# A change to a kernel

A Trainium2 kernel in raw Bass. Each change is traced through the code before it is run; then its result is given, and at the end why.

## The inputs

From the reference program:

~~~python
D_MODEL = 1024
BATCH = 1
SEQ = 1024
DEPTH = 2
GRID_W = 64
EPS = 1e-6
A_HEADS = 8
A_HEAD_DIM = D_MODEL // 16
A_WIDTH = A_HEADS * A_HEAD_DIM
CONV_WIDTH = 3
B_GROUPS = 4
B_GROUP_DIM = D_MODEL // 8
B_WIDTH = B_GROUPS * B_GROUP_DIM
EVEN_IN = 4 * A_WIDTH + 2 * B_WIDTH
EVEN_MIX = A_WIDTH + B_WIDTH
HEAD_DIM = 128
N_HEADS = D_MODEL // HEAD_DIM
N_KV_HEADS = N_HEADS // 4
Q_WIDTH = N_HEADS * HEAD_DIM
KV_WIDTH = N_KV_HEADS * HEAD_DIM
ODD_IN = 2 * Q_WIDTH + 2 * KV_WIDTH
ROPE_THETA = 10000.0
Q_BLOCK = 128
N_EVEN = (DEPTH + 1) // 2
N_ODD = DEPTH // 2
DEPTH_2 = 1
D_MIX = 2 * D_MODEL
D_POOL = D_MIX // 2
D_MLSTM = D_MIX - D_POOL
POOL_WINDOWS = (2, 4, 8, 16)
N_POOL_GROUPS = len(POOL_WINDOWS)
POOL_GROUP_DIM = D_POOL // N_POOL_GROUPS
N_HEADS_2 = 4
HEAD_DIM_2 = D_MLSTM // N_HEADS_2
QKV_BLOCK = 4
N_QKV_BLOCKS = D_MLSTM // QKV_BLOCK
CONV_WIDTH_2 = 5
CHUNK = 128
N_DIRS = 2
NEG_INF = -1e30
_drawn_inputs = setup_inputs
def setup_inputs(seed=0):
    out = dict(first_inputs(seed))
    for name, value in second_inputs(seed + 1).items():
        if name != "x":
            out[name + "_2"] = value
    return out
def setup_inputs(seed=0):
    import zlib
    import numpy as np
    out = dict(_drawn_inputs(seed))
    spreads = {}
    factors = {'norm_odd': 8.0, 'q_gain': 8.0, 'k_gain': 8.0, 'conv_b_2': 4.996}
    for name, (base, spread) in spreads.items():
        noise = np.random.default_rng([zlib.crc32(name.encode()), seed]).standard_normal(out[name].shape)
        drawn = base * np.exp(spread * noise) if base else spread * noise
        out[name] = __import__('jax').numpy.asarray(drawn.astype(out[name].dtype))
    for name, factor in factors.items():
        out[name] = (out[name] * factor).astype(out[name].dtype)
    return out
~~~

## The kernel

This version passes the check below. Parts that the changes do not touch are left out, as marked.

~~~python
from contextlib import ExitStack
import numpy as np
import concourse.bass as bass
from concourse import mybir
P = 128
S = 1024
D = 1024
KT = D // P
HALF = 512
EPS = 1e-6
F32 = mybir.dt.float32
F32R = mybir.dt.float32r
# ... lines 13 to 21 left out
SCORE_SCALE = float(P) ** -0.5
# ... lines 23 to 70 left out
    half, cols = block_slot(block_index(u) + k // QUAD)
# ... lines 72 to 102 left out
    def link(instruction, semaphore=None):
        semaphore = step if semaphore is None else semaphore
        instruction.then_inc(semaphore, 1)
        count[id(semaphore)] = count.get(id(semaphore), 0) + 1
        eng.wait_ge(semaphore, count[id(semaphore)])
# ... lines 108 to 111 left out
def build(nc, x_t, weight_units, channel_params, ident_in, dft_d, dft_s, rope, edge, block_mask,
          qkv_blocks, gate_w, gate_b, pool_w, out):
    ctx = ExitStack()
    with ctx:
# ... lines 116 to 145 left out
        eps_col = keep("eps_col", [P, 1])
        eps2_col = keep("eps2_col", [P, 1])
        ln_ahead = keep("ln_ahead", [P, 1])
# ... lines 149 to 333 left out
        rstd_f = keep("rstd_f", [P, S])
        sq_f = keep("sq_f", [P, 2, S])
        acc_f = keep("acc_f", [P, S])
        pair = [ctx.enter_context(nc.psum_tensor(f"pair{i}", [P, S], F32)) for i in range(2)]
        aux = ctx.enter_context(nc.psum_tensor("aux", [P, 4 * HALF], F32))
# ... lines 339 to 355 left out
        sq_ready, stat_done, rstd_ready = sem("sq_ready"), sem("stat_done"), sem("rstd_ready")
        acc_ready = sem("acc_ready")
# ... lines 358 to 412 left out
        out_made = sem("out_made")
        pool_out = sem("pool_out")
        factor = aux[:, 3 * HALF:4 * HALF]
# ... lines 416 to 532 left out
        def _(sp):
# ... lines 534 to 620 left out
            sp.wait_ge(rstd_ready, 4)
# ... lines 622 to 771 left out
            sp.dma_start(rstd_f[:, :], r_dram).then_inc(r_loaded, 16)
# ... lines 773 to 797 left out
        def _(pool):
# ... lines 799 to 855 left out
                    src = w_raw[:, (u + 1) % RAW, HALF:S]
                else:
                    pool.wait_ge(w_loaded[u % RAW], 16 * (u // RAW + 1))
                    src = w_raw[:, u % RAW, 0:HALF] if name == "P1" else w_raw[:, u % RAW, HALF:S]
                if at < 4:
                    pool.wait_ge(unit_done, FAST - 1 + half)
                else:
                    pool.wait_ge(product_done, at - 2 if at - RING_STEP in (0, 1, 2) else at - 3)
                pool.tensor_copy(hi, src).then_inc(w_hi_done, 1)
                if name not in SUM_OF:
                    pool.wait_ge(w_hi_done, FAST + at + 1)
                    pool.tensor_tensor(lo, src, hi, ALU.subtract).then_inc(block_made, 1)
            for u in range(2, FAST):
                split(u)
            block(0, "P1")
            for q in range(PAIRS):
                if q >= 1:
                    block(q, "P1")
                    block(q - 1, "P4")
                block(q, "P5")
                block(q, "P6")
                block(q, "P2")
                block(q, "P7")
                block(q, "P3")
            block(PAIRS - 1, "P4")
            def block2(p, name):
                s, i = SECOND[p], ORDER2.index(name)
                half, cols = slot_of(p, name)
                hi, lo = w_hi[:, half, cols], w_lo[:, half, cols]
                if name in LOW_ORDER2:
                    pool.wait_ge(sum_made, 4 * PAIRS + 4 * p + SUM_OF[name] + 1)
                    src = w_sum[:, SUM_OF[name] % 3, :]
                elif name == "P4":
                    pool.wait_ge(w_loaded[(s + 1) % RAW], 16 * ((s + 1) // RAW + 1))
                    src = w_raw[:, (s + 1) % RAW, HALF:S]
                else:
                    pool.wait_ge(w_loaded[s % RAW], 16 * (s // RAW + 1))
                    src = w_raw[:, s % RAW, 0:HALF] if name == "P1" else w_raw[:, s % RAW, HALF:S]
                pool.wait_ge(*block_read[block_index(s) + i - 4])
                pool.tensor_copy(hi, src).then_inc(w_hi_done, 1)
                if name not in LOW_ORDER2:
                    pool.wait_ge(w_hi_done, cast_at(p, name))
                    pool.tensor_tensor(lo, src, hi, ALU.subtract).then_inc(block_made if name == "P1" else w_split, 1)
            for u in range(BASE[1], BASE[5]):
                if u in SECOND:
                    for name in ORDER2:
                        block2(SECOND.index(u), name)
                        if SECOND.index(u) == LAST_MZ and name == "P2":
                            mask(0)
                elif not in_pair(u):
                    split(u)
            for u in range(BASE[5], BASE[5] + 2):
                split(u)
            def scaled(h, n, d):
                c = n if d == 0 else CH - 1 - n
                cols = slice(c * P, (c + 1) * P)
                if n in (1, CH // 2):
                    half = n // (CH // 2)
                    pool.wait_ge(gr_loaded[half], 16 * NDIR * (h + 1))
                if n >= 3:
                    pool.wait_ge(ab_done, sums_before(h, n - 2, d) + 1)
                elif h >= 1:
                    pool.wait_ge(ab_done, sums_before(h - 1, CH - n, d) + 1)
                pool.tensor_tensor(cq[:, n % 2, d, :, :], c_rows[:, 2 * h:2 * h + 2, cols],
                                   g_rep[:, d, cols].unsqueeze(1).broadcast_to([P, 2, P]),
                                   ALU.mult).then_inc(cq_ready, 1)
            pool.wait_ge(m_done, 1)
            for h in range(MH):
                pool.wait_ge(row_in[h], ROW_IN[h])
                if h >= 1 and h + 1 < MH:
                    mask(h + 1)
                for n in range(1, CH):
                    for d in range(NDIR):
                        scaled(h, n, d)
                    if h == 0 and n == 2:
                        mask(1)
            for u in range(BASE[5] + 2, UNITS):
                if u in SECOND:
                    for name in ORDER2:
                        block2(SECOND.index(u), name)
                elif not in_pair(u):
                    split(u)
            pool.wait_ge(copied, LAST_COPY)
            pool.wait_ge(rstd_ready, 7)
            for k in POOL_LAST:
                pool.tensor_tensor(xf[:, k, HALF:S], xf[:, k, HALF:S], rstd_f[:, HALF:S], ALU.mult).then_inc(pool_out, 1)
        @block.tensor
        def _(pe):
            def unit(u, job, hi, lo, layer, kt0=0, wait_operand=False, first=True, last=True, slots=None, read=None, between=None,
                     beside=None):
                pe.wait_ge(w_split, plain(u + 1))
                if first and job >= 2:
                    pe.wait_ge(pair_free[bank(job)], job // 2)
                for k in range(KT):
                    if wait_operand:
                        pe.wait_ge(op_ready, OP0[layer] + kt0 + k + 1)
                    mm = unit_tile(u, job, hi, lo, k, kt0, first, last, slots)
                    if k == KT - 1:
                        mm.then_inc(unit_done, 1)
                    elif read is not None:
                        mm.then_inc(read, 1)
                    if between is not None and k == KT // 2 - 1:
                        between()
                    if beside is not None:
                        beside(k)
            def unit_tile(u, job, hi, lo, k, kt0=0, first=True, last=True, slots=None):
                acc = space(job)
                khi = slots[kt0 + k] if slots else kt0 + k
                klo = LO_SLOT[kt0 + k] if slots else kt0 + k
                wh = weight_tile(w_hi, u, k)
                wl = weight_tile(w_lo, u, k)
                for n, (w, x, kx) in enumerate(((wh, hi, khi), (wh, lo, klo), (wl, hi, khi))):
                    for half in range(2):
                        cols = slice(half * HALF, (half + 1) * HALF)
                        mm = pe.matmul(acc[:, cols], w, x[:, kx, cols],
                                       start=(first and k == 0 and n == 0),
                                       stop=(last and k == KT - 1 and n == 2))
                return mm
            def high_products(u, k, hi, slot, acc=None, first=True):
                acc = pair[bank(u)] if acc is None else acc
                for w in (w_hi, w_lo):
                    for half in range(2):
                        cols = slice(half * HALF, (half + 1) * HALF)
                        pe.matmul(acc[:, cols], weight_tile(w, u, k), hi[:, slot, cols],
                                  start=(first and k == 0 and w is w_hi), stop=False)
            def low_products(u, k, lo, last, acc=None, kt0=0):
                acc = pair[bank(u)] if acc is None else acc
                for half in range(2):
                    cols = slice(half * HALF, (half + 1) * HALF)
                    mm = pe.matmul(acc[:, cols], weight_tile(w_hi, u, k), lo[:, kt0 + k, cols],
                                   start=False, stop=(last and k == KT - 1))
                return mm
            def first_pair(u, layer, hi, lo, slots=tuple(range(KT)), last=True, free=None, between=None, begun=0,
                           acc=None, ahead=KT // 2):
                pe.wait_ge(w_split, plain(u + 1))
                pe.wait_ge(pair_free[bank(u)], u // 2)
                for k in range(begun, KT):
                    pe.wait_ge(hi_ready, OP0[layer] + k + 1)
                    high_products(u, k, hi, slots[k], acc)
                pe.wait_ge(w_split, plain(u + 2))
                pe.wait_ge(pair_free[bank(u + 1)], (u + 1) // 2)
                if free is not None:
                    free()
                for k in range(ahead):
                    high_products(u + 1, k, hi, slots[k])
                for k in range(KT):
                    pe.wait_ge(op_ready, OP0[layer] + k + 1)
                    mm = low_products(u, k, lo, last, acc)
                mm.then_inc(unit_done, 1)
                if between is not None:
                    between()
                for k in range(ahead, KT):
                    high_products(u + 1, k, hi, slots[k])
                for k in range(KT):
                    mm = low_products(u + 1, k, lo, last)
                mm.then_inc(unit_done, 1)
            def norm_stats(n, acc, o):
                pe.wait_ge(acc_ready, (KT - 1) * (n + 1))
                for half in range(2):
                    cols = slice(half * HALF, (half + 1) * HALF)
                    mm = pe.matmul(o[:, cols], ones[:, :], acc[:, cols], start=True, stop=True)
                mm.then_inc(stat_done, 1)
            def part_sums(made, hi, lo, o):
                pe.wait_ge(part_lo, made)
                for half in range(2):
                    cols = slice(half * HALF, (half + 1) * HALF)
                    pe.matmul(o[:, cols], ones_r[:, :], hi[:, cols], start=True, stop=False)
# ... lines 1023 to 1042 left out
            def last_rows(u, hi, lo):
# ... lines 1044 to 1047 left out
                def first_stats():
                    pe.wait_ge(acc_ready, (KT - 1) * 3 + KT - 2)
                    half_stats(0, acc_f, sq_f[:, (KT - 1) % 2, :], aux[:, 0:S])
                half_products(u, u, 1, hi, lo, KT, True, True, between=first_stats).then_inc(half_done, 1)
                half_products(u + 1, u + 1, 1, hi, lo, KT, True, True).then_inc(half_done, 1)
                pe.wait_ge(acc_ready, (KT - 1) * 3 + KT - 1)
                half_stats(1, acc_f, sq_f[:, (KT - 1) % 2, :], aux[:, 0:S])
# ... lines 1055 to 1081 left out
            def fft_channels(j):
                pe.wait_ge(parts_ready, j + 1)
                if j == 0:
                    pe.wait_ge(tables_in, 48)
                    pe.wait_ge(rstd_ready, 1)
# ... lines 1087 to 1166 left out
            for g in range(KV_HEADS):
# ... lines 1168 to 1172 left out
                if g == 0:
                    pe.wait_ge(rstd_ready, 2)
# ... lines 1175 to 1337 left out
            def gates(t, which):
                if which == 0:
                    if t == 0:
                        pe.wait_ge(rstd_ready, 4)
# ... lines 1342 to 1617 left out
        def _(act):
# ... lines 1619 to 1623 left out
            def square(n, k, x, sq, acc):
                if k >= 3:
                    act.wait_ge(acc_ready, (KT - 1) * n + k - 2)
                link(act.activation(acc[:, :] if k == 0 else sq[:, k % 2, :], x[:, k, :], ACT.Square),
                     sq_ready)
            def gained(k, x, gain, hi):
                link(act.activation(hi[:, k, :], x[:, k, :], ACT.Copy, scale=col(gain, k)), hi_ready)
            def norm_ahead(bias=eps_col):
                link(act.activation(ln_ahead[:, :], bias[:, :], ACT.Ln, bias=bias[:, :]))
            def norm_rstd(count, sums, rstd, bias=eps_col):
                act.wait_ge(stat_done, count)
                link(act.activation(rstd[:, :], sums, ACT.Ln, bias=bias[:, :], scale=1.0 / D))
                link(act.activation(rstd[:, :], rstd[:, :], ACT.Exp, scale=-0.5), rstd_ready)
# ... lines 1637 to 1652 left out
            link(act.activation(ln_ahead[:, :], eps_col[:, :], ACT.Copy))
            act.wait_ge(par_in, 16)
            act.wait_ge(x_first, 16)
            link(act.activation(op_hi[:, 0, 0:HALF], xa[:, 0, 0:HALF], ACT.Copy, scale=col("norm_even", 0)), x_half_hi)
            act.wait_ge(x_loaded[0], 16)
            link(act.activation(op_hi[:, 0, HALF:S], xa[:, 0, HALF:S], ACT.Copy, scale=col("norm_even", 0)), hi_ready)
# ... lines 1659 to 1663 left out
            norm_ahead()
            act.wait_ge(op_ready, QUAD)
            for k in range(QUAD):
                link(act.activation(xa[:, k, HALF:S], xa[:, k, HALF:S], ACT.Copy, scale=col("norm_even", k)), copied)
# ... lines 1668 to 1675 left out
            link(act.activation(cmb_hi[:, 0], cmb_raw[:, 0], ACT.Copy, scale=-1.0), copied)
# ... lines 1677 to 1751 left out
            act.wait_ge(acc_ready, (KT - 1) * 2)
            link(act.activation(sums_a_hi[:, :], acc_a[:, :], ACT.Copy), part_hi)
            norm_ahead()
# ... lines 1755 to 1765 left out
            def head_rstd():
                link(act.activation(rstd_b[:, :], rstd_b[:, :], ACT.Exp, scale=-0.5), qrstd)
            def head_ln(src, cols):
                link(act.activation(rstd_b[:, cols], src, ACT.Ln, bias=eps_col[:, :], scale=1.0 / P))
# ... lines 1770 to 1805 left out
            def exponentials(t):
# ... lines 1807 to 1809 left out
                link(act.activation(prob[:, t % 2, :], aux[:, (t % 2) * S:(t % 2 + 1) * S], ACT.Exp,
                                     bias=stat_b[:, t % 2, 0:1], scale=SCORE_SCALE,
# ... lines 1812 to 1858 left out
            for k in range(KT):
                act.wait_ge(x_done, KT + k + 1)
                link(act.activation(op_hi[:, k, :], xc[:, k, :], ACT.Copy, scale=gain_both[:, k:k + 1]), hi_ready)
                square(2, k, xc, sq_c, acc_c)
            act.wait_ge(acc_ready, (KT - 1) * 3)
            link(act.activation(sums_g_hi[:, :], acc_g[:, :], ACT.Copy), part_hi)
            link(act.activation(sums_c_hi[:, :], acc_c[:, :], ACT.Copy), part_hi)
            norm_ahead(eps2_col)
            act.wait_ge(stat_done, 3)
            link(act.activation(rstd_g[:, :], aux[:, S:2 * S], ACT.Ln, bias=eps2_col[:, :], scale=1.0 / D))
            act.wait_ge(stat_done, 4)
            link(act.activation(rstd_c[:, :], aux[:, 0:S], ACT.Ln, bias=eps_col[:, :], scale=1.0 / D))
            link(act.activation(rstd_g[:, :], rstd_g[:, :], ACT.Exp, scale=-0.5), rstd_ready)
            link(act.activation(rstd_c[:, :], rstd_c[:, :], ACT.Exp, scale=-0.5), rstd_ready)
# ... lines 1873 to 1885 left out
            def block_scaled(rows, k):
# ... lines 1887 to 1889 left out
                link(act.activation(part, part, ACT.Copy, scale=col_k), t_scaled)
# ... lines 1891 to 1927 left out
            link(act.activation(gate_rows[:, :], aux[0:16, 2 * HALF:4 * HALF], ACT.Identity,
                                 bias=gb_sb[:, :]), gate_ready)
# ... lines 1930 to 1948 left out
            link(act.activation(l_in[:, :], l_in[:, :], ACT.Exp, scale=-1.0))
            link(act.activation(l_in[:, :], l_in[:, :], ACT.Ln, bias=ones[0:NDIR * MH * CH, 0:1]), row_act)
# ... lines 1951 to 1975 left out
            def gate_factors():
                act.wait_ge(row_dve, 3)
                for out, src, scale in ((low_tok, m_seq, -1.0), (gr_tok, f_exp, 1.0), (key_tok, i_exp, 1.0)):
                    link(act.activation(out[d0, :], src[d0, :], ACT.Exp, scale=scale))
                    link(act.activation(out[d1, :], src[d1, ::-1], ACT.Exp, scale=scale))
                link(act.activation(dec_tok[:, :], dec_sum[:, :], ACT.Exp))
# ... lines 1982 to 2002 left out
            def weigh_keys(h, m):
# ... lines 2004 to 2009 left out
                link(act.activation(k_w[:, ks // 2 % 2, d, :], k_tok[:, h % 2, c, :], ACT.Copy, scale=g_tok[:, c, r:r + 1]),
                     kw_ready)
            def decayed(h, q):
# ... lines 2013 to 2019 left out
                link(act.activation(bm_b[:, d, cols], bm_b[:, d, cols], ACT.Exp,
                                     bias=g_tok[:, c, r:r + 1]), e_ready)
            def factor_ln(h):
                act.wait_ge(bn_ready, h + 1)
                link(act.activation(rstd_h[:, :], bn2[:, h % 2, :, 1], ACT.Ln, bias=eps_col[:, :]))
            def factor_exp(h):
                link(act.activation(rstd_h[:, :], rstd_h[:, :], ACT.Exp, scale=-0.5), rh_ready)
# ... lines 2027 to 2045 left out
            def norm_step(h, c):
                if c == 0:
                    act.wait_ge(shift_ready, h + 1)
                link(act.activation(h_tok[h][:, c, :], h_tok[h][:, c, :], ACT.Identity,
                                     bias=shift_h[:, c:c + 1], scale=rstd_h[:, c:c + 1]))
                if c == CH - 1:
                    signal(ln_done)
            def out_skip(h, i):
# ... lines 2054 to 2060 left out
                link(act.activation(out_buffer(h)[:, i, :], c_rows[:, n, :], ACT.Copy, scale=col("skip", n)),
# ... lines 2062 to 2073 left out
                                     ACT.Copy), acp_ready)
            weigh_keys(0, 0)
            weigh_keys(0, 1)
            for h in range(MH):
                for m in range(NDIR * CH):
                    kh, km = (h, m + 2) if m + 2 < NDIR * CH else (h + 1, m + 2 - NDIR * CH)
                    if kh < MH and km < NDIR * (CH - 1):
                        weigh_keys(kh, km)
                    sum_copy(h, m)
                    if h + 1 < MH and PREP_FROM <= m < PREP_FROM + PREP:
                        take(h + 1, m - PREP_FROM)
                    if h >= 1 and m == FACTOR_AT[h][0]:
                        factor_ln(h - 1)
                    if h >= 1 and m == FACTOR_AT[h][1]:
                        factor_exp(h - 1)
                    if h >= 1 and m in LN_AT[h]:
                        for c in LN_AT[h][m]:
                            norm_step(h - 1, c)
                    if h >= 1 and m in SKIP_AT[h]:
                        out_skip(h - 1, SKIP_AT[h].index(m))
                    if h == LAST and m in EARLY_HI:
                        y3_hi(EARLY_HI[m])
                    if h + 1 < MH and m in DECAY_AT[h]:
                        for q in range(*DECAY_AT[h][m]):
                            decayed(h + 1, q)
            for k in range(4, KT):
                y3_hi(k)
            for i in range(2):
                out_skip(MH - 1, i)
            link(act.activation(ln_ahead[:, :], eps_col[:, :], ACT.Ln, bias=eps_col[:, :]))
            factor_ln(MH - 1)
            factor_exp(MH - 1)
            for c in range(CH):
                norm_step(MH - 1, c)
            def partial_row(e):
                u = BASE[5] + e
                act.wait_ge(unit_done, plain(u + 1))
                act.wait_ge(op_ready, OP0["y3"] + e + 1)
                link(act.activation(xf[:, e, :], pair[bank(u)][:, :], ACT.Copy), skip_ready)
                signal(pair_free[bank(u)])
            def block3_hi(n, name):
                act.wait_ge(t_summed, T_SUMMED0 + T3 + n + 1)
                for t in range(2):
                    act.wait_ge(y_stored[t], stored("y3", 2 * KT - 2 + t))
                link(act.activation(t3_hi[:, T_SLOT[name]], t3_raw[:, T_SLOT[name]], ACT.Copy), t_hi_made)
            def partial_pair(p):
                e = SECOND[p] - BASE[5]
                act.wait_ge(op_ready, OP0["y3"] + min(e + 2, KT))
                product_copy2(p, "P1", xf[:, e, 0:HALF])
                product_copy2(p, "P5", xf[:, e + 1, HALF:S])
                if p > PAIR3:
                    y3_hi(KT)
                product_copy2(p, "P6", xf[:, e, HALF:S])
            act.wait_ge(h_done, NDIR * CH * MH)
            act.wait_ge(upd_done, NDIR * (CH - 1) * MH)
            partial_row(0)
            partial_row(1)
            block3_hi(0, "P5")
            block3_hi(1, "P7")
            partial_row(2)
            block3_hi(2, "P6")
            block3_hi(3, "P4")
            partial_row(3)
            partial_pair(PAIR3)
            partial_pair(PAIR3 + 1)
            for k in range(KT + 1, 2 * KT):
                y3_hi(k)
            for k in range(KT - 2):
                act.wait_ge(x_done, 2 * KT + k + 1)
                square(3, k, xf, sq_f, acc_f)
            def half_square(k, half):
                cols = slice(half * HALF, (half + 1) * HALF)
                act.wait_ge(x_done, 2 * KT + k + 1 + 2 * half)
                if half == 0:
                    act.wait_ge(acc_ready, (KT - 1) * 3 + k - 2)
                link(act.activation(sq_f[:, k % 2, cols], xf[:, k, cols], ACT.Square), sq_ready)
            for half in range(2):
                cols = slice(half * HALF, (half + 1) * HALF)
                if half == 0:
                    half_square(KT - 2, half)
# ... lines 2154 to 2160 stand in the diff
                            half_square(KT - 2, 1)
# ... lines 2162 to 2170 stand in the diff
            def low_part(lo, full, hi, done):
                link(dve.tensor_tensor(lo, full, hi, ALU.subtract), done)
            def gained_low(k, x, gain, op0, hi, lo):
                dve.wait_ge(hi_ready, op0 + k + 1)
                link(dve.scalar_tensor_tensor(out=lo[:, k, :], in0=x[:, k, :], scalar=gain,
                                              in1=hi[:, k, :], op0=ALU.mult, op1=ALU.subtract), op_ready)
            def low(k, full, op0, hi=None, lo=None):
                dve.wait_ge(hi_ready, op0 + k + 1)
                low_part((op_lo if lo is None else lo)[:, k, :], full,
                         (op_hi if hi is None else hi)[:, k, :], op_ready)
            def accumulate(n, k, sq, acc, weighted=None):
                dve.wait_ge(sq_ready, KT * n + k + 1)
                if weighted is not None:
                    if k == 0:
                        link(dve.tensor_scalar(weighted[:, :], acc[:, :], gain2[:, 0:1], None, ALU.mult))
                    else:
                        link(dve.scalar_tensor_tensor(out=weighted[:, :], in0=sq[:, k % 2, :],
                                                      scalar=gain2[:, k:k + 1], in1=weighted[:, :],
                                                      op0=ALU.mult, op1=ALU.add))
                if k >= 1:
                    link(dve.tensor_tensor(acc[:, :], acc[:, :], sq[:, k % 2, :], ALU.add), acc_ready)
            def free(unit_no):
                signal(pair_free[bank(unit_no)])
            link(dve.memset(ones[:, :], 1.0), ready0)
            link(dve.memset(eps_col[:, :], EPS), ready0)
            link(dve.memset(eps2_col[:, :], EPS * EPS), ready0)
            link(dve.tensor_copy(ones_r[:, :], ones[:, :]))
            link(dve.memset(u_pad[:, 0:1], 0.0))
            link(dve.memset(u_pad[:, S + 1:S + 2], 0.0))
            dve.wait_ge(par_in, 16)
            final = par[:, PARAMS["final_norm"]:PARAMS["final_norm"] + KT]
            link(dve.tensor_tensor(gain2[:, :], final, final, ALU.mult))
            link(dve.tensor_scalar(gain2[:, :], gain2[:, :], EPS, None, ALU.add))
            link(dve.tensor_tensor(gain_both[:, :], final,
                                   par[:, PARAMS["norm_in"]:PARAMS["norm_in"] + KT], ALU.mult))
            for half, (made, done) in enumerate(((x_half_hi, x_half_op), (hi_ready, op_ready))):
                cols = slice(half * HALF, (half + 1) * HALF)
                dve.wait_ge(made, 1)
                link(dve.scalar_tensor_tensor(out=op_lo[:, 0, cols], in0=xa[:, 0, cols], scalar=col("norm_even", 0),
                                              in1=op_hi[:, 0, cols], op0=ALU.mult, op1=ALU.subtract), done)
            for k in range(1, KT):
                gained_low(k, xa, col("norm_even", k), 0, op_hi, op_lo)
            for k in range(KT):
                accumulate(0, k, sq_a, acc_a)
            def gained_sum(out, k, cols, other, op):
                link(dve.scalar_tensor_tensor(out=out, in0=xa[:, k, cols], scalar=col("norm_even", k), in1=other,
                                              op0=ALU.mult, op1=op))
            left, right = slice(0, HALF), slice(HALF, S)
            for k in range(QUAD):
                dve.wait_ge(copied, k + 1)
                gained_sum(cmb_raw[:, 0, k, :], k, left, xa[:, k, right], ALU.subtract)
            signal(cmb_summed)
            for k in range(QUAD):
                gained_sum(cmb_raw[:, 1, k, :], QUAD + k, right, xa[:, k, right], ALU.subtract)
            signal(cmb_summed)
            for k in range(QUAD):
                gained_sum(xa[:, k, right], QUAD + k, right, cmb_raw[:, 0, k, :], ALU.add)
            signal(cmb_summed)
            for k in range(QUAD):
                gained_sum(xa[:, QUAD + k, left], QUAD + k, left, xa[:, k, right], ALU.subtract)
            signal(cmb_summed)
            dve.wait_ge(copied, QUAD + 1)
            link(dve.scalar_tensor_tensor(out=cmb_lo[:, 0], in0=cmb_raw[:, 0], scalar=-1.0, in1=cmb_hi[:, 0],
                                          op0=ALU.mult, op1=ALU.subtract), cmb_low)
            def weight_sum(q, n):
                u = FAST + 2 * q
                e0, e1 = w_raw[:, u % RAW, :], w_raw[:, (u + 1) % RAW, :]
                if n == 0:
                    dve.wait_ge(w_loaded[u % RAW], 16 * (u // RAW + 1))
                    dve.wait_ge(w_loaded[(u + 1) % RAW], 16 * ((u + 1) // RAW + 1))
                    link(dve.tensor_tensor(w_sum[:, 0, :], e1[:, 0:HALF], e1[:, HALF:S], ALU.add), sum_made)
                elif n == 1:
                    link(dve.tensor_tensor(w_sum[:, 1, :], w_sum[:, 0, :], e0[:, 0:HALF], ALU.subtract), sum_made)
                elif n == 2:
                    link(dve.tensor_tensor(w_sum[:, 2, :], e0[:, 0:HALF], e1[:, 0:HALF], ALU.subtract), sum_made)
                else:
                    link(dve.tensor_tensor(w_sum[:, 0, :], e0[:, HALF:S], w_sum[:, 1, :], ALU.subtract), sum_made)
            def sum_low_part(q, name):
                at = place(q, name)
                half, cols = ring(at) // 2, slice(ring(at) % 2 * HALF, (ring(at) % 2 + 1) * HALF)
# ... lines 2251 to 2253 left out
            dve.wait_ge(rstd_ready, 1)
# ... lines 2255 to 2261 left out
            def fold_parts(j):
# ... lines 2263 to 2270 left out
                def combine(dst, a, scale, b, op, done=None):
                    link(dve.scalar_tensor_tensor(out=dst, in0=a, scalar=scale, in1=b, op0=ALU.mult, op1=op), done)
# ... lines 2273 to 2408 left out
            dve.wait_ge(rstd_ready, 2)
# ... lines 2410 to 2482 left out
            def normalise(t):
                dve.wait_ge(exp_done, t + 1)
                link(dve.reciprocal(stat_b[:, t % 2, 3:4], stat_b[:, t % 2, 1:2]))
# ... lines 2486 to 2646 left out
            dve.wait_ge(rstd_ready, 3)
# ... lines 2648 to 2915 left out
            def denominators(h, n):
# ... lines 2917 to 2922 left out
                link(dve.reciprocal(part[:, 1, :], part[:, 0, :]))
# ... lines 2924 to 3032 left out
                pair_sum(PAIR3, n)
            for name in ("P7", "P6", "P4"):
                block3_sum(name)
            block3_low("P5")
            pair_low(PAIR3, "P5")
            block3_low("P6")
            pair_low(PAIR3, "P6")
            block3_low("P7")
            pair_sum(PAIR3, 3)
            block3_low("P4")
            pair_low(PAIR3, "P7")
            pair_low(PAIR3, "P3")
            pair_c11(PAIR3, partial_rows(PAIR3))
            for n in range(2):
                pair_sum(PAIR3 + 1, n)
            pair_c22(PAIR3, partial_rows(PAIR3))
            pair_sum(PAIR3 + 1, 2)
            pair_low(PAIR3 + 1, "P5")
            pair3_first_row(PAIR3)
            pair_low(PAIR3 + 1, "P6")
            pair3_second_row(PAIR3)
            pair_sum(PAIR3 + 1, 3)
            pair_low(PAIR3 + 1, "P7")
            pair_low(PAIR3 + 1, "P3")
            pair_c11(PAIR3 + 1, partial_rows(PAIR3 + 1))
            for k in range(8, 10):
                y_low(k)
            pair_c22(PAIR3 + 1, partial_rows(PAIR3 + 1))
            y_low(10)
            pair3_first_row(PAIR3 + 1)
            y_low(11)
            pair3_second_row(PAIR3 + 1)
            for k in range(12, 16):
                y_low(k)
            dve.wait_ge(r_loaded, 16)
            def residual(k):
                dve.wait_ge(x_loaded[k], 64)
                if k < QUAD:
                    dve.wait_ge(skip_ready, 2 * MH + k + 1)
                link(dve.scalar_tensor_tensor(out=x_row[:, :], in0=x_row[:, :], scalar=col("final_norm", k),
                                       in1=rstd_f[:, :], op0=ALU.mult, op1=ALU.mult))
                link(dve.tensor_tensor(xf[:, k, :], xf[:, k, :], x_row[:, :], ALU.add), shift_ready)
            def whole_sum(k):
                u = BASE[5] + KT + k
                dve.wait_ge(unit_done, plain(u + 1))
                link(dve.tensor_tensor(xf[:, k, :], pair[bank(u)][:, :], xf[:, k, :], ALU.add), x_done)
                signal(pair_free[bank(u)])
            def half_sum(k, half):
                cols = slice(half * HALF, (half + 1) * HALF)
                dve.wait_ge(half_done, 2 * half + k - KT + 3)
                link(dve.tensor_tensor(xf[:, k, cols], pair[bank(BASE[5] + KT + k)][:, cols],
                                       xf[:, k, cols], ALU.add), x_done)
            def half_accumulate(half):
                cols = slice(half * HALF, (half + 1) * HALF)
                dve.wait_ge(sq_ready, KT * 4 - 1 + 2 * half)
                link(dve.tensor_tensor(acc_f[:, cols], acc_f[:, cols], sq_f[:, (KT - 2) % 2, cols], ALU.add), acc_ready)
            RESIDUAL_AT = ((1, 2), (3, 4), (5, 6), (7,), (), ())
            residual(0)
            for k in range(KT - 2):
                if k >= 1:
                    accumulate(3, k - 1, sq_f, acc_f)
                whole_sum(k)
                for n in RESIDUAL_AT[k]:
                    residual(n)
            accumulate(3, KT - 3, sq_f, acc_f)
            half_sum(KT - 2, 0)
            half_accumulate(0)
            half_sum(KT - 1, 0)
            def final(half, k):
                cols = slice(half * HALF, (half + 1) * HALF)
                link(dve.scalar_tensor_tensor(out=xf[:, k, cols], in0=xf[:, k, cols], scalar=col("norm_out", k),
                                       in1=rstd_f[:, cols], op0=ALU.mult, op1=ALU.mult), out_made)
            dve.wait_ge(rstd_ready, 5)
            for k in range(2):
                final(0, k)
            half_sum(KT - 2, 1)
            for k in range(2, KT - 4):
                final(0, k)
            half_accumulate(1)
            half_sum(KT - 1, 1)
# ... lines 3113 to 3118 stand in the diff
                                                  in1=factor, op0=ALU.mult, op1=ALU.mult), out_made)
def _tables():
    f = np.float32
    n = np.arange(P)
    ang = 2 * np.pi * np.outer(n, n) / P
    scale = 1.0 / np.sqrt(S * P)
    c, s = np.cos(ang) * scale, np.sin(ang) * scale
    dft_d = np.stack([np.concatenate([c, s], 1), np.concatenate([-s, c], 1)], 1)
    k = np.arange(S).reshape(P, RADIX).T
    phase = 2 * np.pi * (n[:, None, None] * k[None]) / S
    sign = np.where(np.arange(RADIX) < HALF_SET, -1.0, 1.0)
    dft_s = np.stack([np.cos(phase), sign[None, :, None] * np.sin(phase)], 1)
    pairs = P // 4
    inv = (f(10000.0) ** (-np.arange(pairs, dtype=f) / f(pairs))).astype(f)
    t = np.arange(S)
    row, colm = (t // 64).astype(f), (t % 64).astype(f)
    a = np.concatenate([row[None] * inv[:, None], colm[None] * inv[:, None]], 0).astype(f).astype(np.float64)
    cs, sn = np.cos(a), np.sin(a)
    rope = np.stack([np.concatenate([cs, cs]), np.concatenate([-sn, sn])], 1)
    edge = np.ones((4, 2, PAD))
    for g, w in enumerate(WINDOWS):
        left = (w - 1) // 2
        right = w - 1 - left
        for t_ in range(left):
            edge[g, 0, t_] = w / (t_ + right + 1)
        for j in range(right):
            edge[g, 1, PAD - right + j] = w / (left + 1 + right - 1 - j)
    i = np.arange(P)
    block_mask = (i[:, None] // 4 == np.arange(32)[None]).astype(f)
    return {"ident_in": np.eye(P), "dft_d": dft_d, "dft_s": dft_s, "rope": rope,
            "edge": np.broadcast_to(edge, (P, 4, 2, PAD)), "block_mask": block_mask}
def _units(w, blocks):
    out = []
    for b in blocks:
        cols, k0 = b if isinstance(b, tuple) else (b, 0)
        part = w[k0 * P:(k0 + KT) * P][:, cols]
        out.append(part.reshape(KT, P, P).transpose(1, 0, 2).reshape(P, KT * P))
    return out
def kernel(**inputs):
    import concourse.bacc as _bacc
    from concourse.bass_utils import run_bass_kernel_spmd as _run
    a = {k: np.asarray(v) for k, v in inputs.items()}
    def cols(b):
        return np.arange(b * P, (b + 1) * P)
    pair_order = np.concatenate([np.arange(0, P, 2), np.arange(1, P, 2)])
    units = []
    for j in range(AB):
        units += _units(a["w_in_even"][0], [cols(b) for b in (16 + j, j, 8 + j, 20 + j, 4 + j, 12 + j)])
    made = np.concatenate([cols(b) for j in range(AB) for b in (AB + j, j)])
    units += _units(a["w_out_even"][0][made], [cols(e) for e in range(KT)])
    w = a["w_in_odd"][0]
    for g in range(KV_HEADS):
        units += _units(w, [cols(HEADS + g)[pair_order], cols(HEADS + KV_HEADS + g)])
    for h in range(HEADS):
        units += _units(w, [cols(h)[pair_order], cols(HEADS + 2 * KV_HEADS + h)])
    units += _units(a["w_out_odd"][0], [cols(e) for e in range(KT)])
    w = a["w_in_2"][0]
    units += _units(w, [cols(16 + t) for t in range(KT)])
    for g in range(4):
        units += _units(w, [cols(b) for b in (2 * g, 2 * g + 1, 8 + 2 * g, 9 + 2 * g)])
    units += _units(w, [cols(24 + t) for t in range(KT)])
    units += _units(a["w_out_2"][0], [(cols(e), KT * i) for e, i in Y3_UNITS])
    def by_block(v):
        return v.reshape(-1, P).T
    def taps(v):
        return v.reshape(v.shape[0], -1, P).transpose(2, 1, 0).reshape(P, -1)
    params = {"norm_even": by_block(a["norm_even"][0]), "conv_w": taps(a["conv_w"][0]),
              "norm_odd": by_block(a["norm_odd"][0]), "final_norm": by_block(a["final_norm"]),
              "norm_in": by_block(a["norm_in_g_2"][0]), "norm_out": by_block(a["norm_out_g_2"]),
              "q_gain": np.stack([a["q_gain"][0][pair_order], a["q_gain"][0][np.roll(pair_order, P // 2)]], 1),
              "k_gain": np.stack([a["k_gain"][0][pair_order], a["k_gain"][0][np.roll(pair_order, P // 2)]], 1),
              "pool_scale": by_block(a["pool_scale_2"][0]), "conv_w2": taps(a["conv_w_2"][0]),
              "conv_b2": by_block(a["conv_b_2"][0]), "mh_norm": by_block(a["mh_norm_w_2"][0]),
              "skip": by_block(a["skip_w_2"][0])}
    qkv = np.stack([a[k][0] for k in ("w_q_2", "w_k_2", "w_v_2")]).reshape(3, KT, 32, 4, 4)
    straight = qkv.reshape(3, KT, P, 4).transpose(2, 0, 1, 3)
    turned = qkv.transpose(0, 1, 2, 4, 3).reshape(3, KT, P, 4).transpose(2, 0, 1, 3)
    gw = a["w_gates_2"][0].reshape(NDIR, 3 * KT, P, 2, MH).transpose(2, 1, 3, 0, 4).reshape(P, 3 * KT, 16)
    gb = a["b_gates_2"][0].reshape(NDIR, 2, MH).transpose(1, 0, 2).reshape(16, 1)
    arrays = {"x_t": a["x"][0].T.reshape(KT, P, S), "weight_units": np.stack(units),
# ... lines 3199 to 3209 left out
    return r.results[0]["out"].reshape(D, S).T.reshape(1, S, D)
~~~

## The check

Each version is built for the chip and then run in the instruction-level simulator with its race detector on. The run must end, and the outputs must be finite and agree with the reference within bounds. A version can fail by a data race, a semaphore race, a deadlock, NaN or inf, wrong values, a read of memory that it has not written, or a refusal by the build. The simulator fills memory that was never written with NaN and refuses most reads of bytes that still belong to an earlier tile. The race detector takes semaphore waits and drains, with what follows from them, as order. Queue order serves between TensorE's matmuls and transposes, except in the row-tile case below; on another engine it does not order a compute instruction's write after an earlier compute instruction's read, whatever the distance. It also counts as data races, when nothing orders them, two engines on one PSUM bank and 32-partition quadrant, reads included; two matmuls from different row tiles of one tiling mode into one bank and quadrant; and two Pool instructions in which different Q7 cores both read or both write the same 16 partitions, the cores being counted from each operand's start partition. A wait on an engine's compute instruction covers its earlier compute instructions. Most reads of SBUF or PSUM bytes last written under another tensor's name are refused, padding included.

## Change 1, to the kernel above

~~~diff
--- before.py
+++ after.py
@@ -2154,7 +2154,7 @@
                     half_square(KT - 1, half)
                     norm_ahead()
                     norm_rstd(5, aux[:, cols], rstd_f[:, cols])
-                    norm_ahead()
+                    link(act.activation(ln_ahead[:, :], eps_col[:, :], ACT.Sqrt, bias=eps_col[:, :]))
                     for k in POOL_LAST:
                         link(act.activation(xf[:, k, HALF:S], xf[:, k, HALF:S], ACT.Copy, scale=col("norm_out", k)), copied)
                         if k == POOL_LAST[0]:
@@ -2162,9 +2162,10 @@
                 else:
                     half_square(KT - 1, half)
                     act.wait_ge(stat_done, 6)
-                    link(act.activation(sq_f[:, 0, cols], aux[:, cols], ACT.Ln, bias=eps_col[:, :], scale=1.0 / D))
-                    link(act.activation(factor, sq_f[:, 0, cols], ACT.Exp, scale=-0.5), rstd_ready)
-                    link(act.activation(rstd_f[:, cols], sq_f[:, 0, cols], ACT.Exp, scale=-0.5), rstd_ready)
+                    link(act.activation(rstd_f[:, cols], aux[:, cols], ACT.Sqrt, bias=eps_col[:, :], scale=1.0 / D),
+                         rstd_ready)
+                    act.wait_ge(acc_ready, (KT - 1) * 3 + KT)
+                    link(act.activation(rstd_f[:, cols], factor, ACT.Copy), rstd_ready)
         @block.vector
         def _(dve):
             link, signal = linker(dve, dve_step)
@@ -3113,6 +3114,7 @@
             for k in range(KT - 4, KT):
                 final(0, k)
             dve.wait_ge(rstd_ready, 6)
+            link(dve.reciprocal(factor, rstd_f[:, HALF:S]), acc_ready)
             for k in range(KT):
                 if k not in POOL_LAST:
                     link(dve.scalar_tensor_tensor(out=xf[:, k, HALF:S], in0=xf[:, k, HALF:S], scalar=col("norm_out", k),
~~~

### Trace

1. The hunks, in order.
 - ACT, half 0 branch: the second `norm_ahead()` (a Ln on `eps_col`) becomes a Sqrt on `eps_col` into `ln_ahead`.
 - ACT, half 1 branch: Ln into `sq_f[:, 0, cols]` and two Exps (to `factor` and `rstd_f[:, cols]`) become a Sqrt from `aux[:, cols]` into `rstd_f[:, cols]` (`rstd_ready`), a wait on `acc_ready` and a Copy from `factor` into `rstd_f[:, cols]` (`rstd_ready`).
 - DVE: after `dve.wait_ge(rstd_ready, 6)`, a `reciprocal` from `rstd_f[:, HALF:S]` into `factor`, incrementing `acc_ready`.

2. Is the Sqrt warm-up legal? `ln_ahead` is [P, 1] fp32 and is written only by ACT. `eps_col` holds 1e-6 from the DVE memset, so the result is finite. The pointer bias has the same form as the Ln had. This closes.

3. Do the `rstd_ready` counts still match? Printed increments on ACT: the waits for 1 and 2, then `rstd_g` and `rstd_c` make 3 and 4, and `norm_rstd(5, ...)` makes 5. The new Sqrt gives 6 and the Copy 7. DVE waits for 6, Pool for 7. Both totals are unchanged.

4. Is `(KT - 1) * 3 + KT` the right value? It is 21 + 8 = 29. DVE's `accumulate` gives 7 per norm for n = 0, 1, 2, which is 21. For n = 3, k runs to KT - 3 = 5, and k = 1..5 gives 26. `half_accumulate(0)` gives 27 and `half_accumulate(1)` gives 28. These agree with the PE waits of 27 and 28 in `last_rows`. The reciprocal gives 29. Only DVE increments the semaphore in the printed lines, so ACT's wait cannot be met by another increment.

5. Can the exchange hang? ACT: stat_done 6, Sqrt, rstd_ready 6. DVE: wakes, reciprocal, acc_ready 29. ACT: wakes, Copy, rstd_ready 7. Pool: wakes. No step needs a later one, so there is no cycle.

6. Are values and operands right? Sqrt(sum/D + eps), then its reciprocal, equals the old exp(-0.5 ln(...)). The DVE write into PSUM is fp32, which the Trainium skill's PSUM page permits, and ACT may read PSUM. `rstd_f[:, HALF:S]` is written by the Sqrt before the reciprocal reads it. The Copy overwrites those bytes only after `acc_ready` 29, so that write follows the reciprocal's read. Pool reads them after 7. DVE's remaining uses of `rstd_f` are `final(0, k)`, on columns 0:HALF. SBUF is ordered here.

7. Which PSUM banks are touched? `aux` is [P, 4 * HALF] fp32: 512 columns, or 2 KiB, per bank. The Sqrt reads `aux[:, HALF:S]`, bank 1 of `aux`, after stat_done 6. `factor = aux[:, 3 * HALF:4 * HALF]` is bank 3. The DVE reciprocal writes bank 3 while ACT may only be in its wait, having finished the Sqrt through `link`. That pair is ordered by `rstd_ready` 6.

8. What runs beside ACT's new Copy? Its source is `factor`, bank 3, all 128 partitions. It begins once `acc_ready` reaches 29. On DVE, `link` for the reciprocal also waits only for 29, and the next instructions are the loop `for k in range(KT): if k not in POOL_LAST:` with `scalar_tensor_tensor(... in1=factor ...)`. The first such trip reads bank 3, all 128 partitions. Does DVE wait for the Copy anywhere? The printed loop holds no wait on `rstd_ready` 7, and each trip's link increments `out_made` and waits on that count, from DVE itself. Does ACT wait for the loop? Its only wait before the Copy is 29, which precedes the loop. So the Copy and the trips are unordered.

9. Did the old version have this overlap? There ACT wrote `factor`, raised 6, and then its second Exp read `sq_f` in SBUF and wrote `rstd_f` in SBUF, so ACT left the bank before DVE entered it. The new Copy brings ACT back to bank 3 exactly when DVE reads it. The Trainium skill's PSUM page says that ScalarE and VectorE reading one bank and quadrant together raise a collision, reads included. The check counts that as a data race.

10. Other places: `sq_f[:, 0, cols]` loses a write and no printed later reader needs it. Pool multiplies in SBUF only.

11. Weighing: the semaphore counts, values and progress hold. The one fault is ACT's Copy reading `factor` beside DVE's loop reading `factor`; both are released by the same `acc_ready` 29, with no order between them on any schedule. The forecast is a data race through a PSUM bank conflict.

Verdict before the run: it fails with a data race (chance of passing: 4 in 100).

### Result

The version failed with a data race.

~~~text
PsumBankConflict: PSUM bank conflict (core 0): Activation READ(aux) and the earlier DVE READ(aux) both use PSUM bank 7, partitions 0-31, and nothing orders them: the earlier instruction is DVE instruction #1553 and engine Activation is only synchronized with DVE instructions through #1552.
Prior Instruction I-17756 : DVE TensorScalarPtr wait:S[acc_ready]>=29 out=[dt.float32@xf_186_set+512:[[8192, 128], [1, 512]]] in=[dt.float32@xf_186_set+512:[[8192, 128], [1, 512]], dt.float32@par_49_set+44:[[128, 128], [1, 1]], dt.float32@aux_set+1536:[[2048, 128], [1, 512]]] op0=AluOpType.mult reverse0=False op1=AluOpType.mult reverse1=False apply_transpose=False is_tensor_scalar_addr=False is_scalar_tensor_tensor=True is_tensor_tensor_scan=False negate_second_output=False  update:S[out_made]++1
Current Instruction I-13336 : ACT Activation wait:S[acc_ready]>=29 out=[dt.float32@rstd_f_194_set+512:[[1024, 128], [1, 512]]] in=[dt.float32@aux_set+1536:[[2048, 128], [1, 512]], 0, 1, 0] func=ActivationFunctionType.Copy  update:S[rstd_ready]++1
~~~

## Trying a fix

Step 8 found it. Bank 7 is bank 3 of `aux`; DVE #1553 is the loop's first multiply, after reciprocal #1552, and Activation is I-13336, the Copy. Both wait only for `acc_ready` 29. DVE must wait for the Copy's existing `rstd_ready` 7, which needs no new increment.

~~~diff
--- before.py
+++ after.py
@@ -3116,4 +3116,5 @@
             dve.wait_ge(rstd_ready, 6)
             link(dve.reciprocal(factor, rstd_f[:, HALF:S]), acc_ready)
+            dve.wait_ge(rstd_ready, 7)
             for k in range(KT):
                 if k not in POOL_LAST:
~~~

The Copy raises `rstd_ready` to 7 on completion, so every loop read of `factor` follows it. The Copy needs only the reciprocal's `acc_ready` 29, issued before the new wait, so no cycle arises, and Pool already reaches 7 by the same increment. No count changes. The remaining risk is a fault the first one hid, such as an unprinted user of bank 7 or a numerical bound on Sqrt; both look unlikely. Chance of passing: 93 in 100.

The patched version passed the check.

The run confirms that making DVE wait for `rstd_ready` 7 orders the two reads of `factor` in the simulator, and that the Sqrt, reciprocal and Copy keep the values within bounds; the patched version was not run on a chip. The patch cures the fault and keeps the whole change. It gives up the overlap of ACT's Copy with DVE's final multiplies. The printed code shows no second place to mend.

## Why change 1 failed

The rule is in the check and the message: two engines on one PSUM bank and quadrant, reads included, need an order. The original kept it: ACT wrote `factor`, raised `rstd_ready` to 6, then worked only in SBUF.

A chip would be harmed if the reads overlap: the Trainium skill's PSUM page reports error 1004 and mostly wrong data for colliding ScalarE and VectorE reads. Not run on a chip.

The trace in hindsight. The forecast before the first run was right. Step 8 decided it, and step 9 correctly found what the old order had been.

Step 6 speaks of DVE's remaining uses of `rstd_f`. The earlier reads, in `residual(k)`, take `rstd_f[:, :]`, both halves. Those reads stand in DVE's program before `half_accumulate(1)`, whose count of 28 PE awaits before the sums that ACT's Sqrt reads. The recount of step 4 holds: 21 + 5 + 1 + 1 + 1 = 29, and `rstd_ready` still ends at 7.

Some ground was unprinted. Step 3 takes the first two `rstd_ready` increments from waits, and step 4 the seven per norm for n = 1 and 2 from waits and `accumulate`. Step 2's fp32 rests on the left-out `keep`.

The patched version, which keeps the Sqrt, the reciprocal into `factor` and the Copy, settles in the simulator the doubts about their values, legality and progress.

To carry over. When a change makes one engine read back a PSUM tile that another engine has just written, check whether the writer's next instructions, or another engine's, still read or write that bank and quadrant: a semaphore that orders the write before both readers does not by itself order the two reads, and ScalarE and VectorE reads of one bank and quadrant collide when they overlap.
